# A change to a kernel

A Trainium2 kernel in raw Bass for eight cores. Each change is traced through the code before it is run; then its result is given, and at the end why.

## The inputs

From the reference program:

~~~python
D_MODEL = 1024
BATCH = 1
SEQ = 1024
DEPTH = 1
MEM_LEN = 256
HEAD_DIM = 64
POOL_WINDOWS = (2, 4, 8, 16)
POOL_GROUPS = len(POOL_WINDOWS)
POOL_WIDTH = D_MODEL // 4
POOL_CH = POOL_WIDTH // POOL_GROUPS
SB_WIDTH = D_MODEL // 2
SB_HEADS = SB_WIDTH // HEAD_DIM
MEM_HEADS = 4
MEM_WIDTH = D_MODEL // 4
MEM_HEAD_DIM = MEM_WIDTH // MEM_HEADS
MIX_WIDTH = POOL_WIDTH + SB_WIDTH + MEM_WIDTH
IN_SPLITS = (POOL_WIDTH, POOL_WIDTH, SB_WIDTH, SB_WIDTH, SB_WIDTH, SB_WIDTH, MEM_WIDTH, MEM_WIDTH)
IN_WIDTH = sum(IN_SPLITS)
Q_BLOCK = 128
EPS = 1e-6
DEPTH_2 = 2
N_A = DEPTH_2 // 2
N_B = DEPTH_2 - N_A
CONV_CH = D_MODEL
CONV_W = 3
N_HEADS = D_MODEL // HEAD_DIM
N_KV_HEADS = 4
GROUP = N_HEADS // N_KV_HEADS
WINDOW = 128
BLOCK = 128
ROT_DIM = HEAD_DIM // 4
ROPE_THETA = 500000.0
NEG_INF = -1e30
_drawn_inputs = setup_inputs
def setup_inputs(seed=0):
    out = dict(first_inputs(seed))
    for name, value in second_inputs(seed + 1).items():
        if name != "x":
            out[name + "_2"] = value
    return out
def setup_inputs(seed=0):
    import zlib
    import numpy as np
    out = dict(_drawn_inputs(seed))
    spreads = {}
    factors = {'norm_g': 3.92,
     'mem_norm_g': 8.0,
     'q_norm_g': 8.0,
     'k_norm_g': 8.0,
     'ln_a_2': 2.787,
     'ln_kv_2': 8.0,
     'k_norm_2': 8.0,
     'ln_b_2': 8.0,
     'q_norm_2': 8.0,
     'sinks_2': 64.0}
    for name, (base, spread) in spreads.items():
        noise = np.random.default_rng([zlib.crc32(name.encode()), seed]).standard_normal(out[name].shape)
        drawn = base * np.exp(spread * noise) if base else spread * noise
        out[name] = __import__('jax').numpy.asarray(drawn.astype(out[name].dtype))
    for name, factor in factors.items():
        out[name] = (out[name] * factor).astype(out[name].dtype)
    return out
~~~

## The kernel

This version passes the check below. Parts that the changes do not touch are left out, as marked.

~~~python
import numpy as np
import concourse.bass as bass
from concourse import mybir
from contextlib import ExitStack
F32 = mybir.dt.float32
F32R = mybir.dt.float32r
U32 = mybir.dt.uint32
ACT = mybir.ActivationFunctionType
ALU = mybir.AluOpType
AX = mybir.AxisListType.X
CORES = 8
P = 128
D = 1024
KC = D // P
S = 1024
# ... lines 16 to 19 left out
W = BAND + CONV_HALO
# ... lines 21 to 40 left out
B_PG = (24, 25)
B_MG = (26, 27)
B_OUT1 = 28
B_CONV = 36
B_OUT2 = 68
B_K2 = 76
B_V2 = 78
B_Q2 = 80
B_Z2 = 88
B_OUT3 = 96
NBLK = 104
EARLY = 4
LATE = 6
LAST = (6, 7, 4, 5, 0, 1, 2, 3)
FIRST = LATE + 2
STAGE1 = (B_K[1], B_Q[1], B_K[2], B_Q[2], B_K[3], B_Q[3]) + B_MQ + B_SG[0:2] + tuple(range(B_MEM, B_MEM + 4)) \
    + B_SG[2:4] + B_PV + B_PG + B_MG
OUT_SLOTS = (2, 3, 0, 1, 4, 5)
IN_ORDER = B_V + (B_K[0], B_Q[0]) + STAGE1 + tuple(range(B_OUT1, NBLK))
assert sorted(IN_ORDER) == list(range(NBLK))
def slot_of(b):
    if b in B_V:
        return B_V.index(b)
    if b in (B_K[0], B_Q[0]):
        return FIRST + b
    if b in STAGE1:
        return STAGE1.index(b) % EARLY
    return OUT_SLOTS[(b - B_OUT1) % LATE] if b < B_Q2 else LAST[(b - B_Q2) % len(LAST)]
SLOT = [slot_of(b) for b in range(NBLK)]
SLOT_TURN, SLOT_LAST = [0] * NBLK, [None] * NBLK
for _n, _b in enumerate(IN_ORDER):
    _same = [a for a in IN_ORDER[:_n] if SLOT[a] == SLOT[_b]]
    SLOT_TURN[_b] = 1 + sum(a not in B_V for a in _same)
    SLOT_LAST[_b] = _same[-1] if _same else None
TOKEN_BANKS = (0, 1, 2, 3, 4, 5)
USES = [(f"v{j}", b) for j, b in enumerate(TOKEN_BANKS)]
USES += [("vtok", 6), ("v6", 7), ("v7", 6), ("xnorm0", 0), ("xnorm1", 1), ("k00", 2), ("k01", 3), ("q0", 4)]
_ring = ["k10", "k11", "q1", "k20", "k21", "h0a", "h0b", "q2", "k30", "k31", "q3", "mq0", "mq1", "sg0", "sg1", "h1a",
         "h1b", "qs0", "qs1", "mnorm", "mk0", "mk1", "mv0", "mv1", "ht0", "ht1", "sg2", "mvturn", "mksum", "sg3", "pv0",
         "ha", "pv1", "pg0", "S0", "S1", "S2", "S3", "pg1", "S4", "S5", "mg0", "mg1", "T0", "T1", "A0", "T2", "A1", "T3",
         "pm0", "A2", "T4", "pm1", "T5", "A3", "A4", "A5"]
# ... lines 82 to 88 stand in the diff
         ("bq1", 0), ("bq2", 4), ("bq3", 6), ("qr0", 7), ("bz0", 0), ("s0", 1), ("sb0", 2),
         ("bz1", 7), ("qr1", 4), ("bz2", 0), ("s1", 5), ("sb1", 6), ("t0", 3), ("tb0", 4), ("s2", 1), ("sb2", 2),
         ("bz3", 0), ("a0", 7), ("t1", 3), ("tb1", 4), ("s3", 5), ("sb3", 6), ("a1", 7), ("t2", 3), ("tb2", 4),
         ("f0", 2), ("f1", 5), ("f2", 6), ("a2", 7), ("zt0", 0), ("zt1", 1), ("t3", 3), ("tb3", 4), ("a3", 7),
         ("f3", 3)]
BANK = dict(USES)
Z_BANK, TURN_BANK, VALUE_BANK = 4, 6, 7
BLOCK_USE = dict(enumerate(("mk0", "mk1", "mv0", "mv1"), B_MEM))
for _p in range(PAIRS):
    BLOCK_USE.update({B_K[_p]: f"k{_p}1", B_Q[_p]: f"q{_p}", B_V[_p]: "v7", B_SG[_p]: f"sg{_p}"})
for _c in range(2):
    BLOCK_USE.update({B_MQ[_c]: f"mq{_c}", B_PV[_c]: f"pv{_c}", B_PG[_c]: f"pg{_c}", B_MG[_c]: f"mg{_c}",
                      B_K2 + _c: f"bk{_c}", B_V2 + _c: f"bv{_c}"})
for _c in range(KC):
    BLOCK_USE.update({B_OUT1 + _c: f"o{_c}", B_OUT2 + _c: f"p{_c}"})
    BLOCK_USE.update({B_CONV + 4 * _c + _m: f"c{_c}{_m}" for _m in range(4)})
    BLOCK_USE.update({_b + _c: f"{_n}{_c // 2}" for _b, _n in ((B_Q2, "bq"), (B_Z2, "bz"), (B_OUT3, "f"))})
assert sorted(BLOCK_USE) == list(range(NBLK))
assert len(BANK) == len(USES)
TURN = {n: sum(BANK[m] == BANK[n] for m in list(BANK)[:i + 1]) for i, n in enumerate(BANK)}
C_ID, C_BLK, C_PERM, C_ONES, C_LATE, C_ZERO, C_END = 0, 128, 256, 384, 512, 640, 768
V_G1, V_GM, V_GA, V_GKV, V_GB, V_CONV, V_PS, V_QG, V_KG, V_QG2, V_KG2, V_SINK, V_EPS, V_END = (
    0, 8, 16, 24, 32, 40, 64, 66, 67, 68, 69, 70, 86, 88)
X_MIX_HI, X_MIX_LO, X_H1_HI, X_H1_LO, X_Y = 0, W, 0, W, 2 * W
MIX_ORDER = (2, 3, 4, 0, 1, 6, 5, 7)
GATE_ORDER = (2, 3, 4, 5, 0, 1, 6, 7)
VECTOR_LOWS = (B_OUT1 + 1, B_OUT1 + 2) + tuple(b for b in range(B_K2 + 1, NBLK, 2) if b != B_Q2 + 3)
SCALE_AFTER = (B_Z2 + 4, B_OUT3, B_OUT3 + 1, B_OUT3 + 2)
VECTOR_STEPS = (
    "late_ready halo_key acc_done mk_raw mq_norm0 mv_raw mq_norm1 mv_stack mq_stack0 mq_stack1 mk_norm "
    "k2_raw k2_norm v2_raw k2_rot "
    "win_ready k2_stack q2_sum0 q2_rot0 q2_sum1 q2_stack0 v2_stack q2_rot1 q2_stack1").split()
SCALAR_STEPS = (
    "mq_sq0 mq_sq1 mq_r m_r mk_sq mq_hi0 mq_hi1 mv_hi mk_r mk_hi "
    "r_own k2_sq k2_r k2_hi q2_sq0 q2_r0 v2_hi q2_sq1 q2_hi0 q2_r1 q2_hi1 "
    "z2_raw z2_act").split()
def unit(u):
    return u // 4, u // 2 % 2, u % 2
def own_queries(u):
    return slice(CONV_HALO, W - OWN) if unit(u)[1] else slice(W - OWN, W)
def first_col(u):
# ... lines 130 to 137 left out
def build(nc, xT, memT, wall, poolw, consts, vecs, gainq, cnt, win, rope, ropeq, out):
    ctx = ExitStack()
    with ctx:
# ... lines 141 to 143 left out
        xh, xl = at("xh", 0, [KC, S], F32R), at("xl", 32, [KC, S], F32R)
# ... lines 145 to 160 left out
        xs = at("xs", 96, [KC, W], F32)
        rbc, cst = at("rbc", 128, [S], F32), at("cst", 132, [C_END], F32)
        later, never = at("later", 135, [P], F32R), at("never", 135.5, [P], F32R)
        vec = at("vec", 136, [V_END], F32)
# ... lines 165 to 185 left out
        mx, mh, ml = xw[:, :, 0:M], xh[:, :, 0:M], xl[:, :, 0:M]
# ... lines 187 to 190 left out
        qs = [xl[:, c, 0:2 * W].rearrange("p (h t) -> p h t", h=2) for c in range(2)]
        mt = [xw[:, 2 + n, 0:2 * M].rearrange("p (a b) -> p a b", a=2) for n in range(4)]
        mt += [at(f"mt{n}", 176.25 + 2 * (n - 4), [2, M], F32)[:, :, :] for n in (4, 5)]
        mph = [xl[:, a, 0:HALF].rearrange("p (a b) -> p a b", a=4) for a in (6, 2)]
        mpl = [xl[:, a, 0:HALF].rearrange("p (a b) -> p a b", a=4) for a in (7, 3)]
# ... lines 196 to 202 left out
        sqx, ssx = at("sqx", D0 + 21.5, [W], F32), at("ssx", D0 + 22.5625, [W], F32)
# ... lines 204 to 225 left out
        q2s = xl[:, :, 512:768].rearrange("p c (h t) -> p c h t", h=2)
        ps = ctx.enter_context(nc.psum_tensor("ps", [P, 8, HALF], F32))
# ... lines 228 to 231 left out
        eps = vec[:, V_EPS:V_EPS + 1]
        sems = {}
        def sig(name):
            if name not in sems:
                sems[name] = ctx.enter_context(nc.semaphore(name))
            return sems[name]
# ... lines 238 to 247 left out
        def wait(eng, name, v):
            if v > 0:
                eng.wait_ge(sig(name), v)
        def ready(eng, use):
            eng.wait_ge(sig(f"bank_ready{BANK[use]}"), TURN[use])
        def freed(ins, use):
            ins.then_inc(sig(f"bank_free{BANK[use]}"), 1)
        def bank(use, cols=slice(0, HALF), rows=slice(None)):
            return ps[rows, BANK[use], cols]
        def chain_of(eng, name):
            n = [0]
            def link(ins):
                n[0] += 1
                ins.then_inc(sig(name), 1)
                eng.wait_ge(sig(name), n[0])
# ... lines 263 to 270 left out
        def emptied(eng, use):
            eng.wait_ge(sig(f"bank_free{BANK[use]}"), TURN[use])
        @block.sync
        def _(sy):
# ... lines 275 to 289 left out
            sy.dma_start(vec[:, :], vecs).then_inc(sig("vec_in"), 16)
# ... lines 291 to 320 left out
            sy.dma_start(xs[:, :, :], xT[:, :, T0:]).then_inc(sig("xs_in"), 16)
# ... lines 322 to 341 left out
        def _(pool):
# ... lines 343 to 348 left out
            def memory_square(k):
# ... lines 350 to 352 left out
                else:
                    pool.wait_ge(sig("msq_used"), k)
                    ins = pool.tensor_tensor(msum, msum, msq[:, k % 2, :], ALU.add)
# ... lines 356 to 390 left out
            def window_add(dst, src, off, lag, rows=slice(None)):
                link(pool.tensor_tensor(dst[rows, off + lag:], src[rows, off + lag:], src[rows, off:WU - lag], ALU.add))
# ... lines 393 to 396 left out
            def pooling(c):
                low, top = rows_of(0), rows_of(1)
                emptied(pool, f"pv{c}")
# ... lines 400 to 412 left out
                pool.sem_inc(sig("pooled"), 1)
# ... lines 414 to 517 left out
        def _(sc):
            link = chain_of(sc, "act_chain")
            def copy_hi(b):
                weight_hi(sc, lambda o, i: sc.activation(o, i, ACT.Copy), b)
            def norm(dst, src, scale, done):
                link(sc.activation(dst, src, ACT.Ln, bias=eps, scale=scale))
                sc.activation(dst, dst, ACT.Exp, scale=-0.5).then_inc(sig(done), 1)
            def betas(u):
                c0 = first_col(u)
                sc.wait_ge(sig("z_ready"), u + 1)
                for h in range(2):
                    z = ps[:, Z_BANK + h, c0:]
                    sc.activation(mq[:, u % 2, h, c0:HALF], z, ACT.Sigmoid, scale=-0.125)
                    sc.activation(z, z, ACT.Sigmoid, scale=0.125).then_inc(sig("beta_ready"), 1)
            def weights_hi(u, h):
                c0 = first_col(u)
                sc.wait_ge(sig("a_turned"), 2 * u + h + 1)
                wait(sc, "av_done", 2 * (u - 1) + h + 1)
                sc.activation(split_a[h][:, c0 // P:, 0, :], ps[:, TURN_BANK, c0:].rearrange("p (b q) -> p b q", q=P),
                              ACT.Copy).then_inc(sig("a_hi"), 1)
            def output_low(n):
                sc.wait_ge(sig("av_done"), 4 * (n + 1))
                wait(sc, "y_done", n)
                sc.activation(ylow[0:64, :, :], ps[64:128, VALUE_BANK, :].rearrange("d (h s q) -> d h s q", h=2, s=2)[:, :, 0],
                              ACT.Copy).then_inc(sig("y_low"), 1)
            def halo_betas(g, part):
# ... lines 544 to 548 left out
                sc.activation(h_m[rows, keys], z, ACT.Sigmoid, scale=-0.125)
                freed(sc.activation(h_a[rows, keys], z, ACT.Sigmoid, scale=0.125), use)
# ... lines 551 to 554 left out
            def halo_hi():
                for use, first, count in (("ht0", 0, 4), ("ht1", 4, 2)):
                    ready(sc, use)
                    src, dst = halo_view(use, first, count)
                    sc.activation(dst(0), src, ACT.Copy).then_inc(sig("halo_a_hi"), 1)
            def halo_low():
                ready(sc, "ha")
                src = bank("ha", slice(0, 32), rows_of(1)).rearrange("d (n s t) -> d n s t", s=2, t=2)[:, :, 0]
                sc.activation(h_low[0:64, :, :, :].rearrange("d p h t -> d (p h) t"), src, ACT.Copy)\
                    .then_inc(sig("halo_low"), 1)
            def halo_mixed_hi():
                sc.wait_ge(sig("halo_mixed"), 1)
                sc.activation(xh[:, 2:2 + PAIRS, X_MIX_HI:X_MIX_HI + CONV_HALO], h_mix[:, :, :], ACT.Copy)\
                    .then_inc(sig("halo_hi"), 1)
            def gate_act(n):
                use = ("sg0", "sg1", "sg2", "sg3", "pg0", "pg1", "mg0", "mg1")[n]
                emptied(sc, use)
                wait(sc, "gate_done", n - 1)
                sc.activation(gate_buffer[n % 2][:, :], ybuf[:, GATE_ORDER[n], :], ACT.Sigmoid)\
                    .then_inc(sig("gate_act"), 1)
            def memory_split(k):
# ... lines 576 to 579 left out
                sc.activation(msq[:, k % 2, :], mx[:, k, :], ACT.Square).then_inc(sig("msq_ready"), 1)
                sc.activation(mh[:, k, :], mx[:, k, :], ACT.Copy, scale=vec[:, V_GM + k:V_GM + k + 1])\
                    .then_inc(sig("mh_hi"), 1)
            def memory_query_square(c):
                emptied(sc, f"mq{c}")
                sc.activation(mqr[:, c, :], ybuf[:, 6 + c, :], ACT.Square).then_inc(*mark(f"mq_sq{c}"))
            def memory_norms():
                emptied(sc, "qs0")
                emptied(sc, "qs1")
                emptied(sc, "mnorm")
                link(sc.activation(mqr, mqr, ACT.Ln, bias=eps, scale=1.0 / 64))
                link(sc.activation(mr, mr, ACT.Ln, bias=eps, scale=1.0 / D))
                sc.activation(mqr, mqr, ACT.Exp, scale=-0.5).then_inc(*mark("mq_r"))
                sc.activation(mr, mr, ACT.Exp, scale=-0.5).then_inc(*mark("m_r"))
            def memory_key_square():
                sc.wait_ge(*marked("mk_raw"))
                sc.activation(mkr, km, ACT.Square).then_inc(*mark("mk_sq"))
            def memory_query_hi(c):
                sc.wait_ge(*marked(f"mq_norm{c}"))
                for h in range(2):
                    own = rows_of(h)
                    ins = sc.activation(qs[c][own, h, :], ybuf[own, 6 + c, :], ACT.Copy)
                ins.then_inc(*mark(f"mq_hi{c}"))
            def memory_key_norm():
                emptied(sc, "mksum")
                link(sc.activation(mkr, mkr, ACT.Ln, bias=eps, scale=1.0 / 64))
                sc.activation(mkr, mkr, ACT.Exp, scale=-0.5).then_inc(*mark("mk_r"))
            def memory_keys_hi():
                sc.wait_ge(*marked("mk_norm"))
                for h in range(2):
                    own, oth = rows_of(h), rows_of(1 - h)
                    sc.activation(mkh[own, :, h, :], km[own, :, :], ACT.Copy)
                    ins = sc.activation(mkh[oth, :, h, :], km[own, :, :], ACT.Copy)
                ins.then_inc(*mark("mk_hi"))
            def memory_values_hi():
                ready(sc, "mvturn")
                sc.activation(mvs[:, :, :, 0:64].rearrange("p m h d -> p (m h) d"),
                              bank("mvturn").rearrange("p (a d) -> p a d", d=64), ACT.Copy).then_inc(*mark("mv_hi"))
# ... lines 618 to 623 left out
            def memory_probs_hi(g):
# ... lines 625 to 627 left out
                sc.activation(mph[g % 2].rearrange("p a b -> p (a b)"), bank(f"T{g}"), ACT.Copy)\
                    .then_inc(sig("mp_hi"), 1)
            def memory_low(g):
                ready(sc, f"A{g}")
                wait(sc, "my_done", g)
                sc.activation(mylow[0:64].rearrange("p a b -> p (a b)"), bank(f"A{g}", slice(0, 2 * P), rows_of(1)),
                              ACT.Copy).then_inc(sig("my_low"), 1)
            def mixed_hi(n):
# ... lines 636 to 639 left out
                if c < 2:
                    emptied(sc, f"pm{c}")
# ... lines 642 to 645 left out
                sc.activation(xh[:, c, X_MIX_HI + a:X_MIX_HI + W], ybuf[:, c, a:], ACT.Copy).then_inc(sig("mix_hi"), 1)
            def value_weights_hi(q):
                ks = slice(2 * q, 2 * q + 2)
                sc.wait_ge(sig(f"v_in{q}"), 16 * PAIRS)
                sc.activation(values[0][:, :, ks, :], values[2][:, :, ks, :], ACT.Copy).then_inc(sig("wv_hi"), 1)
            def tokens_hi(k):
                sc.wait_ge(sig(f"x_in{k}"), 16)
                sc.activation(xh[:, k, :], xin[:, k, :], ACT.Copy, scale=vec[:, V_G1 + k:V_G1 + k + 1])\
                    .then_inc(sig("xh_hi"), 1)
            def tokens_square(k):
                if k >= 3:
                    sc.wait_ge(sig("sq_used"), k - 2)
                sc.activation(acc[:, :] if k == 0 else xsq[k % 2][:, :], xin[:, k, :], ACT.Square)\
                    .then_inc(sig("sq_ready"), 1)
            def values_hi(j):
                ready(sc, f"v{j}")
                sc.activation(vst[:, :, j, 0:64], bank(f"v{j}").rearrange("p (n d) -> p n d", d=64),
                              ACT.Copy, scale=rtok[:, j, 0:1]).then_inc(sig("v_hi"), 1)
            def token_norm(a):
                cols = slice(HALF * a, HALF * a + HALF)
                ready(sc, f"xnorm{a}")
                freed(sc.activation(rbc[:, cols], bank(f"xnorm{a}"), ACT.Ln, bias=eps, scale=1.0 / D), f"xnorm{a}")
                emptied(sc, f"xnorm{a}")
                sc.activation(rbc[:, cols], rbc[:, cols], ACT.Exp, scale=-0.5).then_inc(sig("r_ready"), 1)
# ... lines 670 to 682 left out
            freed(sc.activation(flat_r, bank("vtok", slice(0, 2 * BLOCKS)), ACT.Ln, bias=eps, scale=1.0 / D), "vtok")
            emptied(sc, "vtok")
            sc.activation(flat_r, flat_r, ACT.Exp, scale=-0.5).then_inc(sig("rtok_ready"), 1)
# ... lines 686 to 782 left out
                if (u, at) == (14, 1):
                    for g in range(2, MGROUPS):
                        memory_exp(g)
                    gate_act(5)
                if (u, at) == (14, 2):
                    memory_probs_hi(0)
                    copy_hi(B_OUT1)
                    copy_hi(B_OUT1 + 4)
                if (u, at) == (15, 0):
                    memory_probs_hi(1)
                    gate_act(6)
                if (u, at) == (15, 1):
                    memory_low(0)
                    memory_probs_hi(2)
                    copy_hi(B_OUT1 + 1)
                if (u, at) == (15, 2):
                    memory_low(1)
                    memory_probs_hi(3)
                    gate_act(7)
                    copy_hi(B_OUT1 + 2)
            for u in range(UNITS):
                if u and u % 2 == 0:
                    output_low(u // 2 - 1)
                beside(u, 0)
                weights_hi(u, 0)
                if u + 1 < UNITS:
                    betas(u + 1)
                beside(u, 1)
                weights_hi(u, 1)
                beside(u, 2)
            output_low(UNITS // 2 - 1)
            memory_low(2)
            mixed_hi(3)
            copy_hi(B_OUT1 + 3)
            memory_probs_hi(4)
            mixed_hi(4)
            memory_low(3)
            memory_probs_hi(5)
            mixed_hi(5)
            mixed_hi(6)
            memory_low(4)
# ... lines 824 to 837 stand in the diff
            freed(ins, "rnorm1")
            for c in range(KC):
                for m in range(4):
                    copy_hi(B_CONV + 4 * c + m + 4)
                sc.wait_ge(sig("cz_raw"), c + 1)
                sc.activation(zr[:, c % 2, :], zr[:, c % 2, :], ACT.Silu).then_inc(sig("cz_act"), 1)
                sc.wait_ge(sig("cy_ready"), c + 1)
                sc.activation(xh[:, c, X_Y:X_Y + BAND], cy[:, c % 2], ACT.Copy).then_inc(sig("cy_hi"), 1)
            sc.preload_act_table_set("natural_log_exp_and_others")
            for c in range(KC):
                copy_hi(B_OUT2 + c + 4)
                sc.wait_ge(sig("x2_done"), c + 1)
                sc.activation(xh[:, c, 0:BAND], xs[:, c, CONV_HALO:], ACT.Copy,
                              scale=vec[:, V_GKV + c:V_GKV + c + 1]).then_inc(sig("h2_hi"), 1)
                wait(sc, "sq2_used", c)
                sc.activation(sqx[:, 0:BAND], xs[:, c, CONV_HALO:], ACT.Square).then_inc(sig("sq2_ready"), 1)
                sc.activation(xl[:, c, 0:OWN], xs[:, c, W - OWN:], ACT.Copy,
                              scale=vec[:, V_GB + c:V_GB + c + 1]).then_inc(sig("h3_hi"), 1)
            copy_hi(B_Q2)
            copy_hi(B_Q2 + 1)
            ready(sc, "rnorm2")
            link(sc.activation(rbc[:, 0:BAND], bank("rnorm2", slice(0, BAND)), ACT.Ln, bias=eps, scale=1.0 / D))
            freed(sc.activation(rbc[:, 0:BAND], rbc[:, 0:BAND], ACT.Exp, scale=-0.5), "rnorm2")
            ready(sc, "rtok")
            freed(sc.activation(rown[:, :], bank("rtok", slice(0, 1)), ACT.Ln, bias=eps, scale=1.0 / D), "rtok")
            sc.wait_ge(sig(f"bank_free{BANK['rtok']}"), TURN["rtok"])
            sc.activation(rown[:, :], rown[:, :], ACT.Exp, scale=-0.5).then_inc(*mark("r_own"))
            sc.wait_ge(*marked("r_own"))
            def flat(t):
                return t.rearrange("p a b -> p (a b)")
            def own_read(dst, use):
                ready(sc, use)
                freed(sc.activation(dst, bank(use, slice(0, 2 * P)), ACT.Copy, scale=rown[:, 0:1]), use)
                sc.wait_ge(sig(f"bank_free{BANK[use]}"), TURN[use])
            def queries(n):
                return flat(qt[:, KC * n:KC * n + KC, :])
            def query_read(n, m):
                own_read(queries(n)[:, 2 * P * m:2 * P * m + 2 * P], f"bq{2 * n + m}")
            def query_square(n):
                if n:
                    sc.wait_ge(*marked("q2_sum0"))
                sc.activation(flat(qsq[:, :, :]), queries(n), ACT.Square).then_inc(*mark(f"q2_sq{n}"))
            def query_norm(n):
                r = qnorm[:, KC * n:KC * n + KC]
                sc.wait_ge(*marked(f"q2_sum{n}"))
                link(sc.activation(r, r, ACT.Ln, bias=eps, scale=1.0 / 64))
                sc.activation(r, r, ACT.Exp, scale=-0.5).then_inc(*mark(f"q2_r{n}"))
            def query_hi(n):
                cs = slice(4 * n, 4 * n + 4)
                ready(sc, f"qr{n}")
                for h in range(2):
                    ins = sc.activation(q2s[rows_of(h), cs, h, :],
                                        bank(f"qr{n}", rows=rows_of(h)).rearrange("p (c t) -> p c t", c=4), ACT.Copy)
                ins.then_inc(*mark(f"q2_hi{n}"))
            def gate_read(n):
                own_read(zg[:, 2 * P * n:2 * P * n + 2 * P], f"bz{n}")
                if n == 3:
                    sc.sem_inc(*mark("z2_raw"))
            sc.wait_ge(*marked("k2_raw"))
            sc.activation(flat(kt[:, :, :]), flat(k2[:, :, :]), ACT.Square).then_inc(*mark("k2_sq"))
            copy_hi(B_Q2 + 2)
            ready(sc, "kn")
            link(sc.activation(flat(kt[:, :, :]), bank("kn"), ACT.Ln, bias=eps, scale=1.0 / 64))
            sc.activation(flat(kt[:, :, :]), flat(kt[:, :, :]), ACT.Exp, scale=-0.5).then_inc(*mark("k2_r"))
# ... lines 902 to 904 left out
            for h in range(2):
                own, oth = rows_of(h), rows_of(1 - h)
                for to in (own, oth):
                    for c in range(2):
                        ins = sc.activation(kdh[to, 2 * c + h, :], k2[own, c, :], ACT.Copy)
# ... lines 910 to 918 left out
            sc.activation(vs2[:, :, :, 0:64].rearrange("p g b d -> p b g d"),
                          bank("vturn").rearrange("p (b g d) -> p b g d", b=2, g=4), ACT.Copy).then_inc(*mark("v2_hi"))
# ... lines 921 to 928 left out
            def sink_exp(g):
# ... lines 930 to 933 left out
                for q in range(4):
# ... lines 935 to 938 left out
                    if q % 2:
                        freed(ins, use)
                sc.activation(sm[:, g % 2, 2, :], sm[:, g % 2, 2, :], ACT.Exp).then_inc(sig("s_exp"), 1)
            def band_hi(g):
                for n in range(2):
# ... lines 944 to 947 left out
                    sc.activation(p2h[:, n, :], bank(use), ACT.Copy).then_inc(sig("p2_hi"), 1)
            def band_low(g):
                ready(sc, f"a{g}")
                wait(sc, "y2_done", g)
                sc.activation(y2t[0:64, :], bank(f"a{g}", rows=rows_of(1)), ACT.Copy).then_inc(sig("y2_low"), 1)
            def output_hi(g):
                sc.wait_ge(sig("y2_gated"), g + 1)
                cs = slice(2 * g, 2 * g + 2)
                sc.activation(xl[:, cs, 256:384], y2[:, cs, :], ACT.Copy).then_inc(sig("y2_hi"), 1)
# ... lines 957 to 992 left out
        def _(ve):
# ... lines 994 to 1001 left out
            def scaled(dst, use, r, width, col=0):
                ready(ve, use)
                ins = ve.tensor_tensor(dst, bank(use, slice(col, col + width)), r, ALU.mult)
                freed(ins, use)
                return ins
            def is_in(use):
                ve.wait_ge(sig(f"bank_free{BANK[use]}"), TURN[use])
# ... lines 1009 to 1020 left out
            def key_weights(u):
                c0 = first_col(u)
                for h in range(2):
                    wait(ve, "a_turned", 2 * (u - 1) + h + 1)
# ... lines 1025 to 1031 left out
            def output_sum(n):
# ... lines 1033 to 1036 left out
                wait(ve, "y_mixed", p - 1)
                link(ve.tensor_tensor(ylow[0:64, :, :], y[:, :, 1], ylow[0:64, :, :], ALU.add))
                for h in range(2):
                    ins = ve.tensor_tensor(ysb[p % 2][rows_of(h), cols], y[:, h, 0], ylow[0:64, h, :], ALU.add)
# ... lines 1041 to 1046 left out
            def query_read(p):
# ... lines 1048 to 1051 left out
                is_in(f"q{p}")
# ... lines 1053 to 1058 left out
            def read(dst, use, width):
                ready(ve, use)
                freed(ve.tensor_copy(dst, bank(use, slice(0, width))), use)
            def halo_weights():
                for use in ("h0a", "h0b", "h1a", "h1b"):
                    is_in(use)
# ... lines 1065 to 1067 left out
            def halo_lo():
                for n, (use, first, count) in enumerate((("ht0", 0, 4), ("ht1", 4, 2))):
# ... lines 1070 to 1073 left out
                    freed(ve.tensor_tensor(part[0], t.rearrange("p b (g e) -> p b g e", g=2)[:, :, :, 0:8], part[1],
                                           ALU.subtract), use)
            def halo_sum():
# ... lines 1077 to 1079 left out
                link(ve.tensor_tensor(low.rearrange("d p h t -> d (p h) t"),
                                      bank("ha", slice(0, 32), rows_of(0)).rearrange("d (n s t) -> d n s t", s=2, t=2)[:, :, 1],
                                      low.rearrange("d p h t -> d (p h) t"), ALU.add))
                for h in range(2):
                    ins = ve.tensor_tensor(h_y[rows_of(h), :, :], y[:, :, h, 0], low[:, :, h, :], ALU.add)
                freed(ins, "ha")
                is_in("ha")
                ve.sem_inc(sig("halo_y"), 1)
            def memory_lo(k):
                ve.wait_ge(sig("mh_hi"), k + 1)
                ve.scalar_tensor_tensor(ml[:, k, :], mx[:, k, :], vec[:, V_GM + k:V_GM + k + 1], xh.bitcast(F32)[:, k, 0:M],
                                        ALU.mult, ALU.subtract).then_inc(sig("mh_lo"), 1)
            def memory_key_read(c):
                ve.wait_ge(*marked("m_r"))
                scaled(km[:, c, :], f"mk{c}", mr, M)
                if c:
                    is_in("mk0")
                    is_in("mk1")
                    ve.sem_inc(*mark("mk_raw"))
            def memory_value_read(c):
                scaled(vm[:, c, :], f"mv{c}", mr, M)
                if c:
                    is_in("mv0")
                    is_in("mv1")
                    ve.sem_inc(*mark("mv_raw"))
            def memory_query_norm(c):
                ve.wait_ge(*marked("mq_r"))
                link(ve.scalar_tensor_tensor(ybuf[:, 6 + c, :], ybuf[:, 6 + c, :], vec[:, V_QG:V_QG + 1],
                                             mqr[:, c, :], ALU.mult, ALU.mult))
                ve.sem_inc(*mark(f"mq_norm{c}"))
            def memory_query_lo(c):
                ve.wait_ge(*marked(f"mq_hi{c}"))
                for h in range(2):
                    own, oth = rows_of(h), rows_of(1 - h)
                    ins = ve.tensor_tensor(qs[c][oth, h, :], ybuf[own, 6 + c, :], xl.bitcast(F32)[own, c, W * h:W * h + W],
                                           ALU.subtract)
                ins.then_inc(*mark(f"mq_stack{c}"))
            def memory_key_norm():
                ve.wait_ge(*marked("mk_r"))
                ve.scalar_tensor_tensor(km, km, vec[:, V_KG:V_KG + 1], mkr, ALU.mult, ALU.mult).then_inc(*mark("mk_norm"))
            def memory_values_lo():
# ... lines 1121 to 1125 left out
                freed(ins, "mvturn")
                is_in("mvturn")
                ve.sem_inc(*mark("mv_stack"))
# ... lines 1129 to 1136 left out
            def pool_out(c):
                ready(ve, f"pm{c}")
                ve.wait_ge(sig("gate_done"), 5 + c)
                ins = ve.scalar_tensor_tensor(ybuf[:, c, :], bank(f"pm{c}", slice(0, W)), vec[:, V_PS + c:V_PS + c + 1],
                                              ybuf[:, c, :], ALU.mult, ALU.mult)
                freed(ins, f"pm{c}")
            def memory_max(g):
# ... lines 1144 to 1146 left out
                is_in(f"S{g}")
# ... lines 1148 to 1151 left out
            def memory_probs_lo(g):
                ve.wait_ge(sig("mp_hi"), g + 1)
                a = (6, 2)[g % 2]
                ins = ve.tensor_tensor(mpl[g % 2].rearrange("p a b -> p (a b)"), bank(f"T{g}"), xl.bitcast(F32)[:, a, 0:HALF],
                                       ALU.subtract)
                freed(ins, f"T{g}")
            def memory_out(g):
# ... lines 1159 to 1162 left out
                for h in range(2):
                    ins = ve.tensor_tensor(mqn[rows_of(h), c, cols], bank(f"A{g}", slice(P * h, P * h + n), rows_of(0)),
                                           mylow[0:64, h, 0:n], ALU.add)
                freed(ins, f"A{g}")
                is_in(f"A{g}")
                ve.sem_inc(sig("my_done"), 1)
# ... lines 1169 to 1173 left out
            def tokens_lo(k):
                ve.wait_ge(sig("xh_hi"), k + 1)
                ve.scalar_tensor_tensor(xl[:, k, :], xin[:, k, :], vec[:, V_G1 + k:V_G1 + k + 1], xh.bitcast(F32)[:, k, :],
                                        ALU.mult, ALU.subtract).then_inc(sig("xh_lo"), 1)
            def tokens_sum(k):
# ... lines 1179 to 1181 left out
                ve.tensor_tensor(acc[:, :], acc[:, :], xsq[k % 2][:, :], ALU.add).then_inc(sig("sq_used"), 1)
            def values_lo(j):
                ve.wait_ge(sig("v_hi"), j + 1)
                freed(ve.scalar_tensor_tensor(vst[:, :, j, 64:128],
# ... lines 1186 to 1207 left out
            link(ve.tensor_scalar(vec[:, V_QG:V_QG + 1], vec[:, V_QG:V_QG + 1], 0.125, None, ALU.mult))
            link(ve.tensor_scalar(vec[:, V_QG2:V_QG2 + 1], vec[:, V_QG2:V_QG2 + 1], 0.125, None, ALU.mult))
            ve.sem_inc(*mark("acc_done"))
# ... lines 1211 to 1309 left out
                        memory_den(g)
                if (u, at) == (14, 2):
                    gate_read("mg0", 6)
                if (u, at) == (14, 3):
                    for g in range(2, MGROUPS):
                        memory_den(g)
                    memory_probs_lo(0)
                if (u, at) == (15, 0):
                    gate_read("mg1", 7)
                if (u, at) == (15, 1):
                    memory_probs_lo(1)
                if (u, at) == (15, 2):
                    memory_out(0)
                    memory_probs_lo(2)
                    weight_lo(B_OUT1 + 1)
                if (u, at) == (15, 3):
                    memory_out(1)
                    pool_out(0)
                    memory_probs_lo(3)
            def pool_read(c):
                scaled(pu[:, c, :], f"pv{c}", rbc[:, U0:], WU)
            for u in range(UNITS):
                beside(u, 0)
                weights_low(u, 0)
                if u and u % 2 == 0:
                    output_sum(u // 2 - 1)
                beside(u, 1)
                if u + 1 < UNITS:
                    products(u + 1)
                beside(u, 2)
                weights_low(u, 1)
                if u + 1 < UNITS:
                    key_weights(u + 1)
                beside(u, 3)
            output_sum(UNITS // 2 - 1)
            memory_out(2)
            pool_out(1)
            weight_lo(B_OUT1 + 2)
            memory_probs_lo(4)
            memory_out(3)
            memory_probs_lo(5)
# ... lines 1351 to 1370 stand in the diff
            for c in range(KC):
                w = [vec[:, V_CONV + 3 * c + t:V_CONV + 3 * c + t + 1] for t in range(3)]
                v, y = cv[:, c % 2, :], cy[:, c % 2]
                scaled(cr[:, :], f"c{c}0", rw2, W)
                is_in(f"c{c}0")
                scaled(v, f"c{c}1", cr[:, :], W)
                is_in(f"c{c}1")
                if c >= 2:
                    ve.wait_ge(sig("cy_lo"), c - 1)
                link(ve.tensor_scalar(y, v[:, 0:BAND], w[0], None, ALU.mult))
                link(ve.scalar_tensor_tensor(y, v[:, 1:BAND + 1], w[1], y, ALU.mult, ALU.add))
                link(ve.scalar_tensor_tensor(y, v[:, 2:BAND + 2], w[2], y, ALU.mult, ALU.add))
                scaled(br[:, c % 2, :], f"c{c}2", rb, BAND)
                is_in(f"c{c}2")
                link(ve.tensor_tensor(y, y, br[:, c % 2, :], ALU.mult))
                scaled(zr[:, c % 2, :], f"c{c}3", rb, BAND)
                is_in(f"c{c}3")
                ve.sem_inc(sig("cz_raw"), 1)
                ve.wait_ge(sig("cz_act"), c + 1)
                link(ve.tensor_tensor(y, y, zr[:, c % 2, :], ALU.mult))
                ve.sem_inc(sig("cy_ready"), 1)
                ve.wait_ge(sig("cy_hi"), c + 1)
                ve.tensor_tensor(xl[:, c, X_Y:X_Y + BAND], y, xh.bitcast(F32)[:, c, X_Y:X_Y + BAND], ALU.subtract)\
                    .then_inc(sig("cy_lo"), 1)
# ... lines 1395 to 1400 stand in the diff
                ve.sem_inc(sig("x2_done"), 1)
                ve.wait_ge(sig("h2_hi"), c + 1)
                ve.scalar_tensor_tensor(xh[:, c, 256:256 + BAND], xs[:, c, CONV_HALO:], vec[:, V_GKV + c:V_GKV + c + 1],
                                        xh.bitcast(F32)[:, c, 0:BAND], ALU.mult, ALU.subtract).then_inc(sig("h2_lo"), 1)
                ve.wait_ge(sig("sq2_ready"), c + 1)
                wait(ve, "sq2_used", c)
                ve.tensor_tensor(ssx[:, 0:BAND], ssx[:, 0:BAND], sqx[:, 0:BAND], ALU.add).then_inc(sig("sq2_used"), 1)
                ve.wait_ge(sig("h3_hi"), c + 1)
                ve.scalar_tensor_tensor(xl[:, c, 128:256], xs[:, c, W - OWN:], vec[:, V_GB + c:V_GB + c + 1],
                                        xl.bitcast(F32)[:, c, 0:OWN], ALU.mult, ALU.subtract).then_inc(sig("h3_lo"), 1)
                if c in (5, 7):
                    weight_lo(B_K2 + 1 if c == 5 else B_V2 + 1)
            link(ve.tensor_scalar(nsink[:, :], vec[:, V_SINK:V_SINK + 16], -1.0, None, ALU.mult))
            weight_lo(B_Q2 + 1)
            is_in("rnorm2")
            rband = rbc[:, 0:BAND]
            for c in range(2):
                scaled(k2[:, c, :], f"bk{c}", rband, BAND)
            is_in("bk0")
            is_in("bk1")
            ve.sem_inc(*mark("k2_raw"))
            ve.wait_ge(sig("rope_in"), 16)
            ve.wait_ge(sig("win_in"), 16)
            ve.wait_ge(sig("qtab_in"), 32)
            link(ve.tensor_scalar(qtab[:, 2 * ROT:], qtab[:, 2 * ROT:], 0.125, None, ALU.mult))
            ve.wait_ge(*marked("k2_r"))
            ins = ve.scalar_tensor_tensor(k2[:, :, :], k2[:, :, :], vec[:, V_KG2:V_KG2 + 1], kt[:, :, :],
                                          ALU.mult, ALU.mult)
            freed(ins, "kn")
            is_in("kn")
            ve.sem_inc(*mark("k2_norm"))
            for c in range(2):
                scaled(v2[:, c, :], f"bv{c}", rband, BAND)
            is_in("bv0")
            is_in("bv1")
            ve.sem_inc(*mark("v2_raw"))
            ready(ve, "kt")
            ins = ve.tensor_tensor(kt[:, :, :], bank("kt").rearrange("p (a b) -> p a b", b=BAND),
                                   rt[:, 1, :].unsqueeze(1).broadcast_to((P, 2, BAND)), ALU.mult)
            freed(ins, "kt")
            link(ve.tensor_tensor(k2[:, :, :], k2[:, :, :], rt[:, 0, :].unsqueeze(1).broadcast_to((P, 2, BAND)),
                                  ALU.mult))
            is_in("kt")
            link(ve.tensor_tensor(k2[:, :, :], k2[:, :, :], kt[:, :, :], ALU.add))
            ve.sem_inc(*mark("k2_rot"))
            ve.tensor_copy(identr, ident)
            ve.tensor_copy(wnr, wn[:, :]).then_inc(*mark("win_ready"))
            def query_sum(n):
                ve.wait_ge(*marked(f"q2_sq{n}"))
                ve.tensor_reduce(qnorm[:, KC * n:KC * n + KC], qsq[:, :, :], AX, ALU.add).then_inc(*mark(f"q2_sum{n}"))
            def query_rotate(n):
# ... lines 1452 to 1462 left out
                link(ve.tensor_tensor(q[:, :, 0:ROT], q[:, :, 0:ROT], qrot[:, :, :], ALU.add))
                ve.sem_inc(*mark(f"q2_rot{n}"))
            q2f = xl.bitcast(F32)[:, :, 512:768].rearrange("p c (h t) -> p c h t", h=2)
            def query_lo(n):
# ... lines 1467 to 1473 left out
                freed(ins, use)
                is_in(use)
                ve.sem_inc(*mark(f"q2_stack{n}"))
# ... lines 1477 to 1497 left out
            freed(ins, "vturn")
            is_in("vturn")
            ve.sem_inc(*mark("v2_stack"))
# ... lines 1501 to 1510 left out
            def sink_sum(g):
                m = sm[:, g % 2]
                ve.wait_ge(sig("s_exp"), g + 1)
                link(ve.tensor_tensor(m[:, 1, :], m[:, 1, :], m[:, 2, :], ALU.add))
                ve.reciprocal(m[:, 3, :], m[:, 1, :]).then_inc(sig("s_den"), 1)
            def band_lo(g):
                for n in range(2):
# ... lines 1518 to 1520 left out
                    freed(ins, use)
                is_in(f"t{g}")
                is_in(f"tb{g}")
                ve.sem_inc(sig("p2_lo"), 1)
            def band_out(g):
                ve.wait_ge(sig("y2_low"), g + 1)
                for h in range(2):
                    a = bank(f"a{g}", rows=rows_of(0)).rearrange("d (c h t) -> d h c t", c=2, h=2)[:, h]
                    b = y2t[0:64, :].rearrange("d (c h t) -> d h c t", c=2, h=2)[:, h]
                    ins = ve.tensor_tensor(y2[rows_of(h), 2 * g:2 * g + 2, :], a, b, ALU.add)
                freed(ins, f"a{g}")
                is_in(f"a{g}")
                ve.sem_inc(sig("y2_done"), 1)
# ... lines 1534 to 1541 left out
            def output_lo(g):
                cs = slice(2 * g, 2 * g + 2)
                ve.wait_ge(sig("y2_hi"), g + 1)
                ve.tensor_tensor(xl[:, cs, 384:512], y2[:, cs, :], xl.bitcast(F32)[:, cs, 256:384], ALU.subtract)\
# ... lines 1546 to 1585 left out
        def _(pe):
# ... lines 1587 to 1607 left out
            def window(a, z):
                return (lambda k: xh[:, k, a:z]), (lambda k: xl[:, k, a:z])
# ... lines 1610 to 1612 left out
            def scores(u):
# ... lines 1614 to 1616 left out
                if u % 4 == 0:
                    for use in (f"k{p}0", f"k{p}1", f"q{p}"):
                        emptied(pe, use)
                if u == 0:
                    pe.wait_ge(*marked("late_ready"))
                    emptied(pe, "v5")
                wait(pe, "a_ready", 2 * u)
# ... lines 1624 to 1633 left out
            def turn(u, h):
                c0 = first_col(u)
                pe.wait_ge(sig("a_ready"), 2 * u + h + 1)
                if u + h == 0:
                    emptied(pe, "v7")
                wait(pe, "a_split", 2 * u + h)
# ... lines 1640 to 1642 left out
            def attend(u, h):
                p, q, half = unit(u)
                pe.wait_ge(sig("a_split"), 2 * u + h + 1)
                if half + h == 0:
                    if u == 0:
                        emptied(pe, "v6")
                        for j in range(BLOCKS):
                            emptied(pe, f"v{j}")
                    wait(pe, "y_done", u // 2)
# ... lines 1652 to 1656 left out
            def halo_scores(g, part):
# ... lines 1658 to 1661 left out
                if part == "a":
                    emptied(pe, f"k{2 * g + 1}0")
                    emptied(pe, f"k{2 * g + 1}1")
# ... lines 1665 to 1680 left out
            def halo_values(first, last):
                if first == 0:
                    emptied(pe, "ht0")
                    emptied(pe, "ht1")
# ... lines 1685 to 1732 left out
            def memory_values(g):
                c = g // MQBLOCKS
                emptied(pe, f"T{g}")
# ... lines 1736 to 1891 left out
            def value_steps(j, use, part, k, start=False, stop=False):
                x, w = ((xh, 0), (xl, 0), (xh, 1))[part]
# ... lines 1894 to 1917 left out
            for a in range(2):
                both(f"xnorm{a}", ones, acc[:, HALF * a:HALF * a + HALF], HALF)
            keys(0, 0)
            keys(0, 1)
            own(B_Q[0], "q0")
            keys(1, 0, 0, 2)
            scores(0)
            keys(1, 0, 2)
            keys(1, 1, 0, 2)
            for u in range(UNITS):
                turn(u, 0)
                if u + 1 < UNITS:
                    scores(u + 1)
                beside(u, 1)
                turn(u, 1)
                beside(u, 2)
                attend(u, 0)
                beside(u, 3)
                attend(u, 1)
            early = 3
            pe.wait_ge(sig("halo_lo"), 1)
            emptied_z = 2 * UNITS
            pe.wait_ge(sig("a_ready"), emptied_z)
            out1(0, 0, early)
            pool_mix(1)
            memory_turn(5)
            memory_values(3)
            out1(1, 0, early)
            memory_values(4)
            pe.wait_ge(sig("a_split"), 2 * UNITS)
            out1(2, 0, early)
            memory_values(5)
            pe.wait_ge(sig("y_done"), 2 * PAIRS)
            out1(3, 0, early)
            for c in range(4):
                out1(c, early, KC)
            for c in range(4, KC):
                out1(c)
            for c in range(KC):
                for m in range(4):
                    off = CONV_HALO * (m // 2)
                    b, use = B_CONV + 4 * c + m, f"c{c}{m}"
# ... lines 1960 to 1966 stand in the diff
                        chunks=("cy_lo", 0) if c == 0 else None)
            def band_block(n, use):
                project(B_K2 + n, use, *parts(xh, 0, 256, BAND), chunks=("h2_lo", 0) if n == 0 else None)
            def own_pair(b, use, hi, lo, first=0, last=KC, chunks=None):
                s, adds = SLOT[b], use[0] == "f"
                for k in range(first, last):
                    if k == 0:
                        pe.wait_ge(sig(f"w_lo{s}"), SLOT_TURN[b])
                        pe.wait_ge(sig(f"w_lo{s + 1}"), SLOT_TURN[b + 1])
                        if not adds:
                            open_bank(use)
                    if chunks:
                        pe.wait_ge(sig(chunks), k // 2 + 1)
                    dst = bank(use, slice(0, 2 * P))
                    pe.matmul(dst, xl[:, k, hi:hi + OWN], pairs[s][0][:, :, k, :], start=(k == 0 and not adds), stop=False,
                              skip_group_check=adds)
                    pe.matmul(dst, xl[:, k, hi:hi + OWN], pairs[s][1][:, :, k, :], start=False, stop=False,
                              skip_group_check=adds)
                    ins = pe.matmul(dst, xl[:, k, lo:lo + OWN], pairs[s][0][:, :, k, :], start=False, stop=(k == KC - 1),
                                    skip_group_check=adds)
                if last == KC:
                    filled(ins, use)
            band_block(0, "bk0")
            band_block(1, "bk1")
            pe.wait_ge(sig("sq2_used"), KC)
            both("rnorm2", ones, ssx[:, 0:BAND], BAND)
            both("rtok", ssx[:, BAND - OWN:BAND], ones[:, 0:2], 2)
            band_block(2, "bv0")
            pe.wait_ge(*marked("k2_sq"))
            both("kn", blkones, kt[:, :, :].rearrange("p a b -> p (a b)"), HALF)
            band_block(3, "bv1")
            pe.wait_ge(*marked("k2_norm"))
            both("kt", perm, k2[:, :, :].rearrange("p a b -> p (a b)"), HALF)
            pe.wait_ge(sig("h3_lo"), KC)
            own_pair(B_Q2, "bq0", 0, OWN)
            pe.wait_ge(*marked("v2_raw"))
            open_bank("vturn")
            for m in range(2):
                for d in range(2):
                    a = P * (2 * m + d)
                    ins = pe.transpose(bank("vturn", slice(a, a + P)), v2[:, d, P * m:P * m + P], ident)
            filled(ins, "vturn")
# ... lines 2009 to 2057 left out
            def residual(n):
                open_bank(f"f{n}")
                for d in range(2):
                    pe.matmul(bank(f"f{n}", slice(P * d, P * d + P)), xs[:, 2 * n + d, W - OWN:], ident, start=(d == 0),
# ... lines 2062 to 2157 left out
    for core in range(CORES):
# ... lines 2159 to 2169 left out
~~~

## The check

Each version is built for the chip and then run in the instruction-level simulator with its race detector on. The run must end, and the outputs must be finite and agree with the reference within bounds. A version can fail by a data race, a semaphore race, a deadlock, NaN or inf, wrong values, a read of memory that it has not written, or a refusal by the build. The simulator fills memory that was never written with NaN and refuses most reads of bytes that still belong to an earlier tile. The race detector takes semaphore waits and drains, with what follows from them, as order. Queue order serves between TensorE's matmuls and transposes, except in the row-tile case below; on another engine it does not order a compute instruction's write after an earlier compute instruction's read, whatever the distance. It also counts as data races, when nothing orders them, two engines on one PSUM bank and 32-partition quadrant, reads included; two matmuls from different row tiles of one tiling mode into one bank and quadrant; and two Pool instructions in which different Q7 cores both read or both write the same 16 partitions, the cores being counted from each operand's start partition. A wait on an engine's compute instruction covers its earlier compute instructions. Most reads of SBUF or PSUM bytes last written under another tensor's name are refused, padding included.

## Change 1, to the kernel above

~~~diff
--- before.py
+++ after.py
@@ -82,7 +82,7 @@
 USES += [(n, i % 4) for i, n in enumerate(_ring)]
 USES += [(f"o{c}", (4 + c) % 8) for c in range(KC)] + [("rnorm1", 2)]
 SUM_BANK = 2
-CONV_BANKS = (3, 4, 5, 6, 7, 0, 1)
+CONV_BANKS = (4, 5, 6, 7, 0, 1, 3)
 USES += [(f"c{c}{m}", CONV_BANKS[(4 * c + m) % len(CONV_BANKS)]) for c in range(KC) for m in range(4)]
 USES += [(f"p{c}", (3 + c) % 8) for c in range(KC)] + [("rnorm2", 1)]
 USES += [("bk0", 3), ("bk1", 4), ("rtok", 2), ("bv0", 5), ("kn", 3), ("bv1", 6), ("kt", 1), ("bq0", 7), ("vturn", 5),
@@ -824,14 +824,20 @@
             memory_low(5)
             copy_hi(B_OUT1 + 5)
             mixed_hi(7)
+            def square(c):
+                sc.wait_ge(sig("h1_lo"), c + 1)
+                x1 = bank(f"o{c}", slice(0, W))
+                sc.activation(x1, x1, ACT.Square).then_inc(sig("sq1_ready"), 1)
             for c in range(KC):
+                x1 = bank(f"o{c}", slice(0, W))
                 sc.wait_ge(sig("x1_done"), c + 1)
-                sc.activation(xl[:, c, X_H1_HI:X_H1_HI + W], xs[:, c, :], ACT.Copy,
-                              scale=vec[:, V_GA + c:V_GA + c + 1]).then_inc(sig("h1_hi"), 1)
-                wait(sc, "sq1_used", c)
-                sc.activation(sqx[:, :], xs[:, c, :], ACT.Square).then_inc(sig("sq1_ready"), 1)
+                sc.activation(xl[:, c, X_H1_HI:X_H1_HI + W], x1, ACT.Copy, scale=vec[:, V_GA + c:V_GA + c + 1])
+                sc.activation(xs[:, c, :], x1, ACT.Copy).then_inc(sig("x1_kept"), 1)
+                if c:
+                    square(c - 1)
                 if c + LATE < KC + 4:
                     copy_hi(B_OUT1 + c + LATE)
+            square(KC - 1)
             ready(sc, "rnorm1")
             link(sc.activation(rbc[:, 0:W], bank("rnorm1", slice(0, W)), ACT.Ln, bias=eps, scale=1.0 / D))
             ins = sc.activation(rbc[:, 0:W], rbc[:, 0:W], ACT.Exp, scale=-0.5)
@@ -1351,20 +1357,26 @@
             memory_out(4)
             memory_out(5)
             ve.wait_ge(sig("xs_in"), 16)
-            link(ve.memset(ssx[:, :], 0.0))
+            def square_sum(c):
+                ve.wait_ge(sig("sq1_ready"), c + 1)
+                square = bank(f"o{c}", slice(0, W))
+                if c == 0:
+                    ins = ve.tensor_copy(ssx[:, :], square)
+                else:
+                    is_in(f"o{c - 1}")
+                    ins = ve.tensor_tensor(ssx[:, :], ssx[:, :], square, ALU.add)
+                freed(ins, f"o{c}")
             for c in range(KC):
+                x1 = bank(f"o{c}", slice(0, W))
                 ready(ve, f"o{c}")
-                ins = ve.tensor_tensor(xs[:, c, :], bank(f"o{c}", slice(0, W)), xs[:, c, :], ALU.add)
-                freed(ins, f"o{c}")
-                is_in(f"o{c}")
-                ve.sem_inc(sig("x1_done"), 1)
-                ve.wait_ge(sig("h1_hi"), c + 1)
-                ve.scalar_tensor_tensor(xl[:, c, X_H1_LO:X_H1_LO + W], xs[:, c, :], vec[:, V_GA + c:V_GA + c + 1],
+                ve.tensor_tensor(x1, x1, xs[:, c, :], ALU.add).then_inc(sig("x1_done"), 1)
+                ve.wait_ge(sig("x1_kept"), c + 1)
+                ve.scalar_tensor_tensor(xl[:, c, X_H1_LO:X_H1_LO + W], x1, vec[:, V_GA + c:V_GA + c + 1],
                                         xl.bitcast(F32)[:, c, X_H1_HI:X_H1_HI + W], ALU.mult, ALU.subtract)\
                     .then_inc(sig("h1_lo"), 1)
-                ve.wait_ge(sig("sq1_ready"), c + 1)
-                wait(ve, "sq1_used", c)
-                ve.tensor_tensor(ssx[:, :], ssx[:, :], sqx[:, :], ALU.add).then_inc(sig("sq1_used"), 1)
+                if c:
+                    square_sum(c - 1)
+            square_sum(KC - 1)
             is_in("rnorm1")
             rw2, rb = ur[:, :], rbc[:, CONV_HALO:W]
             link(ve.tensor_tensor(rw2, rbc[:, 0:W], rbc[:, 0:W], ALU.mult))
@@ -1395,6 +1407,7 @@
             link(ve.memset(ssx[:, :], 0.0))
             for c in range(KC):
                 ready(ve, f"p{c}")
+                ve.wait_ge(sig("x1_kept"), c + 1)
                 ins = ve.tensor_tensor(xs[:, c, CONV_HALO:], bank(f"p{c}", slice(0, BAND)), xs[:, c, CONV_HALO:], ALU.add)
                 freed(ins, f"p{c}")
                 is_in(f"p{c}")
@@ -1960,7 +1973,7 @@
                     project(b, use, *parts(xl, X_H1_HI + off, X_H1_LO + off, W - off),
                             chunks=("h1_lo", 0) if c == 0 and m == 0 else None)
                     if c == 0 and m == 1:
-                        pe.wait_ge(sig("sq1_used"), KC)
+                        emptied(pe, f"o{KC - 1}")
                         both("rnorm1", ones, ssx[:, :], W)
             for c in range(KC):
                 project(B_OUT2 + c, f"p{c}", lambda k: xh[:, k, X_Y:X_Y + BAND], lambda k: xl[:, k, X_Y:X_Y + BAND],
~~~

### Trace

1. Hunks in order.
 - `CONV_BANKS` is rotated from (3,4,5,6,7,0,1) to (4,5,6,7,0,1,3). This moves `c{c}{m}` and hence the turns of later uses.
 - Scalar loop: reads bank `o{c}` instead of `xs`, writes `xl` h1-high, copies the sum into `xs`, increments `x1_kept`, squares in place in PSUM one trip late, and increments `sq1_ready`. `h1_hi` and the first-phase writes to `sqx` go.
 - Vector loop: the sum is written in place in bank `o{c}`. The low part reads PSUM, and `square_sum` accumulates PSUM squares into `ssx`. The bank is freed only there, and the memset goes.
 - Vector `p` loop: an added wait on `x1_kept`.
 - Tensor queue: the wait before `rnorm1` becomes `emptied(pe, "o7")`.

2. Banks. `(4 + c) % 8` gives o0..o7 = 4,5,6,7,0,1,2,3, and rnorm1 is on 2. The new conv order gives c00=4, c01=5, c02=6, c03=7, c10=0, c11=1, c12=3. Each lands on the bank of o0, o1, o2, o3, o4, o5, o7, in the order the vector engine frees them. A middle trip: c30 has index 12, 12 % 7 = 5, bank 1, last held by c11 (index 5). The last, c73, has index 31, 31 % 7 = 3, bank 7. Then p0=3 follows c63 (index 27), p1=4 follows c70, p4=7 follows c73, p5=0 follows c61, p6=1 follows c62, p7=2 follows rnorm1, and rnorm2=1 follows p6. `TURN` is computed from the same list, so the counts move with the banks. `open_bank` is in left-out lines; its use of the turn tables cannot be read here.

3. Can the later freeing of `o{c}` block the tensor queue? The eight uses have eight distinct banks, so no `o` waits on another `o`. The ring uses on banks 0 to 3 precede them. c00 needs o0 free, which is `square_sum(0)` in vector trip 1. Nothing there depends on c00.

4. Vector and scalar handshake, trip 0. Vector: `ready(o0)`, sum in place, `x1_done`=1, wait `x1_kept`>=1. Scalar: wait `x1_done`>=1, Copy to `xl`, Copy to `xs`, `x1_kept`=1, no square, `copy_hi(B_OUT1 + 6)`. Vector: low part, `h1_lo`=1, no `square_sum`.
 Trip 1: vector sum into o1, `x1_done`=2. Scalar copies, `x1_kept`=2, then `square(0)` waits `h1_lo`>=1, already met, and `sq1_ready`=1. Vector makes `h1_lo`=2, then `square_sum(0)` waits `sq1_ready`>=1.
 Trip 4: scalar `square(3)` waits `h1_lo`>=4, made in vector trip 3; vector `square_sum(3)` waits `sq1_ready`>=4.
 End: `square(7)` waits `h1_lo`>=8 from trip 7, and the trailing `square_sum(7)` waits `sq1_ready`>=8. No cycle appears.

5. Could weights create one? `copy_hi` runs for c=0..5, blocks OUT1+6 to OUT1+11. At c=0 the block reuses the slot of OUT1+0, whose use is filled when `x1_done`=1. At c=5, block OUT1+11 reuses OUT1+5's slot, filled before `x1_done`=6. The extra `square(c - 1)` ahead of it waits only on an earlier vector trip. The o6 and o7 weights come at c=0 and 1, which need only o0 and o1.

6. Does the first Copy, now without an increment, leave `xl` high unordered for the vector read? The vector waits on `x1_kept`, attached to the next scalar instruction, itself a compute instruction, and a wait on an engine's compute instruction covers its earlier compute instructions. The tensor queue reads the high part after `h1_lo`, which follows that wait.

7. PSUM bank conflicts. Accesses to bank `o{c}`: tensor writes; vector sum after `ready`; scalar copies after `x1_done`; vector low read after `x1_kept`; scalar square after `h1_lo`; vector sum of squares after `sq1_ready`; next tensor use after the free. All pairs are chained. While scalar squares o{c-1}, vector may read o{c}: other banks. The Trainium skill's PSUM page warns that two engines colliding on a bank and quadrant, reads included, raise an error; no unordered pair remains on one bank here.

8. Same-engine hazards. Scalar `square(c)` overwrites what its own two copies read: its wait on `h1_lo` >= c+1 implies the vector passed `x1_kept` >= c+1, so the copies had completed. The vector low read after its own in-place sum goes through `x1_done` and `x1_kept`. `ssx`: trip 0 `tensor_copy` writes the whole tile, replacing the memset; later trips start with `is_in(o{c-1})`, the completion of the previous add. That closes read-after-write, and no element of `ssx` is read before it is written.

9. `xs` order. Vector reads `xs[:, c, :]` under `xs_in`, then scalar overwrites it after `x1_done`. The `p` loop reads it after the added wait for `x1_kept` c+1. Later scalar reads follow `x2_done`. `sqx` is now first written with `sq2_ready`, in columns 0:BAND, and the vector reads just those columns.

10. Legality. Vector sum has one PSUM and one SBUF input; low part has PSUM `x1`, SBUF scalar and SBUF `xl`; `square_sum` has one PSUM input. The Trainium skill's PSUM page says a second PSUM tensor input would read as zeros; none has two. PSUM writes are fp32, thus whole words, from vector and scalar. Width W lies in one bank, as `o{c}` already did. Values are unchanged: a fp32 copy and Square of the same sum.

11. `rnorm1`: `emptied(pe, "o7")` waits bank_free3 at o7's turn, incremented by `square_sum(7)`, the last write of `ssx`. c12, the next use of bank 3, comes after rnorm1 in the queue, so the count cannot be met otherwise. The later memset of `ssx` follows `is_in("rnorm1")`, after the tensor read. Semaphores: `h1_hi` and `sq1_used` vanish from the printed lines, `x1_kept` arrives; the count does not grow.

12. Weighing. The riskiest access is the scalar square written in place into a bank the vector has just read; `sc.wait_ge(sig("h1_lo"), c + 1)` closes it, and `sq1_ready` closes the return. No open fault remains, save what the left-out helpers could hide. The forecast is a pass.

Verdict before the run: it passes the check (chance of passing: 88 in 100).

### Result

The version passed the check.

## Why change 1 passed

A near version failed with a data race:

~~~text
PsumBankConflict: PSUM bank conflict (core 0): DVE READ(ps) and the earlier Activation READ(ps) both use PSUM bank 4, partitions 0-31, and nothing orders them: the earlier instruction is Activation instruction #256 and engine DVE is only synchronized with Activation instructions through #255.
Prior Instruction I-1198 : ACT Activation out=[dt.float32@xs_63_set:[[2064, 128], [1, 258]]] in=[dt.float32@ps_set+2048:[[4096, 128], [1, 258]], 0, 1, 0] func=ActivationFunctionType.Copy  update:S[x1_kept]++1
[cut]
~~~

From that version to this one:

~~~diff
--- before.py
+++ after.py
@@ -832,9 +832,8 @@
                 x1 = bank(f"o{c}", slice(0, W))
                 sc.wait_ge(sig("x1_done"), c + 1)
-                sc.activation(xl[:, c, X_H1_HI:X_H1_HI + W], x1, ACT.Copy,
-                              scale=vec[:, V_GA + c:V_GA + c + 1]).then_inc(sig("h1_hi"), 1)
+                sc.activation(xl[:, c, X_H1_HI:X_H1_HI + W], x1, ACT.Copy, scale=vec[:, V_GA + c:V_GA + c + 1])
+                sc.activation(xs[:, c, :], x1, ACT.Copy).then_inc(sig("x1_kept"), 1)
                 if c:
                     square(c - 1)
-                sc.activation(xs[:, c, :], x1, ACT.Copy).then_inc(sig("x1_kept"), 1)
                 if c + LATE < KC + 4:
                     copy_hi(B_OUT1 + c + LATE)
@@ -1372,5 +1371,5 @@
                 ready(ve, f"o{c}")
                 ve.tensor_tensor(x1, x1, xs[:, c, :], ALU.add).then_inc(sig("x1_done"), 1)
-                ve.wait_ge(sig("h1_hi"), c + 1)
+                ve.wait_ge(sig("x1_kept"), c + 1)
                 ve.scalar_tensor_tensor(xl[:, c, X_H1_LO:X_H1_LO + W], x1, vec[:, V_GA + c:V_GA + c + 1],
                                         xl.bitcast(F32)[:, c, X_H1_HI:X_H1_HI + W], ALU.mult, ALU.subtract)\
~~~

The place most exposed is bank 4, use `o0`. It is summed in place, copied twice by the scalar engine, then read by the vector engine for the low half. The code keeps it right by attaching `x1_kept` to the second copy, which sits directly after the first and is the last scalar read before the square, and by `ve.wait_ge(sig("x1_kept"), c + 1)`. By the check's rule a wait on an engine's compute instruction covers its earlier compute instructions, so both copies are done.

In the near version the vector engine waited on `h1_hi`, attached to the first copy, while the copy into `xs` ran later. The message says this: the earlier access is the Activation with `update:S[x1_kept]++1`, #256, reading `ps_set+2048`. 2048 fp32 elements is 4 × 512, bank 4. The vector engine was synchronized only through #255. The vector instruction is cut from the message, but the code fixes it: in trip 0 no square runs, so the first copy, with `h1_hi`, is #255, directly before #256. The in-place sum comes before both copies and the sum of squares waits for a square behind #256, so the read synchronized through #255 alone is the `scalar_tensor_tensor` that writes `X_H1_LO`.

The deciding rule is one bank and quadrant for two engines, reads included; the check states it, and the PSUM page agrees, having measured ScalarE-read against VectorE-read as an error on trn2. The old kernel was protected because its scalar engine and low half read `xs` in SBUF, and the bank was freed after the sum. A chip run of this version: not run.

The trace in hindsight. The forecast was right. Step 7 decided it: it chains the vector low read after `x1_kept`, and step 6 gives the reason that covers the first copy too. Step 12 names the square as the riskiest access, whose guards `h1_lo` and `sq1_ready` stand; the near run broke at the second copy instead, a pair step 7 had already ordered. Step 2's `open_bank` and the weight waits behind step 5 rested on left-out lines; the pass settles for the simulator that the rotated banks and the delayed squares neither deadlock nor race.

To carry over. When a value stays in PSUM so that two engines read it there, check that the second engine's wait covers the first engine's last read of that bank before it, not merely the instruction that produced the operand it needs.
